# A change to a kernel

A Trainium2 kernel in Tile. Each change is traced through the code before it is run; then its result is given, and at the end why.

## The inputs

From the reference program:

~~~python
D_MODEL = 1024
BATCH = 1
SEQ = 1024
DEPTH = 1
DEC_BATCH = 8
DEC_SEQ = 4
PAST_LEN = 4096
PAGE_SIZE = 128
GDN_HEADS = 8
GDN_DK = 64
GDN_DV = 64
GDN_CONV = 4
GDN_CHUNK = 64
GDN_QK_DIM = GDN_HEADS * GDN_DK
GDN_V_DIM = GDN_HEADS * GDN_DV
GDN_CONV_DIM = 2 * GDN_QK_DIM + GDN_V_DIM
MLA_HEADS = 8
MLA_NOPE = 64
MLA_ROPE = 32
MLA_V = 64
MLA_KV_RANK = 128
MLA_Q_DIM = MLA_HEADS * (MLA_NOPE + MLA_ROPE)
ROPE_THETA = 10000.0
ATTN_Q_BLOCK = 128
MIX_WIDTH = GDN_V_DIM + MLA_HEADS * MLA_V
IN_SPLITS = (GDN_CONV_DIM, GDN_V_DIM, GDN_HEADS, GDN_HEADS, MLA_Q_DIM, MLA_KV_RANK, MLA_ROPE)
IN_DIM = sum(IN_SPLITS)
D_FF = 2816
N_MOD = 9
NORM_EPS = 1e-6
kernel_name = "hybrid_gdn_mla_macaron_adaln_step"
~~~

The reference program's inputs, by name, type and shape:

~~~text
x_prompt: float32 [1, 1024, 1024]
x_sample: float32 [8, 4, 1024]
cache_ckv: float32 [1, 320, 128, 128]
cache_krope: float32 [1, 320, 128, 32]
state_conv: float32 [1, 8, 3, 1536]
state_gdn: float32 [1, 8, 8, 64, 64]
page_table: int32 [8, 32]
c_prompt: float32 [1, 1024]
c_sample: float32 [8, 1024]
ada_w: float32 [1, 1024, 9216]
ada_b: float32 [1, 9216]
norm_ffn1: float32 [1, 1024]
ffn1_wi: float32 [1, 1024, 5632]
ffn1_wo: float32 [1, 2816, 1024]
norm_mix: float32 [1, 1024]
w_in: float32 [1, 1024, 2992]
gdn_conv_w: float32 [1, 4, 1536]
gdn_a_log: float32 [1, 8]
gdn_dt_bias: float32 [1, 8]
gdn_norm: float32 [1, 64]
mla_qn_norm: float32 [1, 64]
mla_qr_norm: float32 [1, 32]
mla_ckv_norm: float32 [1, 128]
mla_kr_norm: float32 [1, 32]
mla_kn_norm: float32 [1, 64]
mla_w_uk: float32 [1, 128, 8, 64]
mla_w_uv: float32 [1, 128, 8, 64]
w_out: float32 [1, 1024, 1024]
norm_ffn2: float32 [1, 1024]
ffn2_wi: float32 [1, 1024, 5632]
ffn2_wo: float32 [1, 2816, 1024]
~~~

## The kernel

This version passes the check below. Parts that the changes do not touch are left out, as marked.

~~~python
from contextlib import ExitStack
import numpy as np
import concourse.bass as bass
import concourse.tile as tile
from concourse import mybir
F32 = mybir.dt.float32
F32R = mybir.dt.float32r
I32 = mybir.dt.int32
AF = mybir.ActivationFunctionType
ALU = mybir.AluOpType
AX = mybir.AxisListType
PSUM = bass.MemoryType.PSUM
DRAM = bass.MemoryType.DRAM
P = 128
# ... lines 15 to 19 left out
NS = NSEQ * NQ
# ... lines 21 to 29 left out
CHUNKS = (2, 4, 4, 4, 4, 4)
# ... lines 31 to 37 left out
ORDER = "k0 k1 m0 m1 k2 k3 c0 I0 m2 m3 q0 m4 m5 z0 F0 q1 z1 q2 v0 q3 z2 v1 v2 v3 z3"
# ... lines 39 to 65 left out
    def tile(self, shape, dtype, tag, name):
        return self.pools[tag].tile(shape, dtype, tag=tag, name=name)
class Kernel:
    def __init__(self, tc, ins, outs, dbg=None):
# ... lines 70 to 72 left out
        self.wcount, self.logs, self.silus, self.marks = 0, None, [], {}
# ... lines 74 to 98 left out
    def mm3(self, out, whi, wlo, ahi, alo, first, last, **kw):
# ... lines 100 to 102 left out
        return nc.tensor.matmul(out, wlo, ahi, start=False, stop=last, **kw)
    def setup(self):
# ... lines 105 to 113 left out
        self.hp = self.pool("h", bufs=1, side="right")
        self.forms, self.stage = [None, None], {}
        self.slots = {f"{n}{b}": self.hp for b in range(NB) for n in ("hi", "lo")}
# ... lines 117 to 135 left out
    def load_xb(self, src, eng):
        for b in range(NB):
            eng.dma_start(out=self.xb[b].rearrange("p k t -> p (k t)"), in_=src[b])
# ... lines 139 to 143 left out
        out, at = [], c0
# ... lines 145 to 196 left out
    def ada(self, m0, nm, tp, ps, tag, places=()):
        nc = self.nc
        w = self.i["ada_w"][0]
        acc = ps.tile([P, 512], F32, tag=tag, name="ada")
# ... lines 201 to 211 left out
        for s in range(nk):
# ... lines 213 to 217 left out
            with self.tc.high_priority(AHEAD):
                with self.tc.issue_after(product(2).ins):
                    for j in (3, 0, 1):
                        self.marks["ada"] = product(j).ins
            yield
        row = self.slot(places[0], [P, KT * BW], F32, "adarow")[:, 0:512] if places else tp.tile([P, 512], F32, tag="adarow", name="adarow", bufs=1)
# ... lines 224 to 244 left out
    def norm_squares(self, b, tp, k=0, n=KT, eng=None):
# ... lines 246 to 248 left out
        for k in range(k, k + n, 2):
# ... lines 250 to 255 left out
            else:
                acc = self.nacc[b]
                for j in range(m):
                    self.marks["sq", b] = eng.tensor_tensor(out=acc, in0=acc, in1=sq[:, j], op=ALU.add).ins
    def later(self, n):
        return self.tc.high_priority(-n)
    def norm_sums(self, blocks, tp, ps, late=0):
        nc = self.nc
        W = BW // 4
        ss = ps.tile([P, 512], F32, tag="C", name="ss")
        n = 4 * len(blocks)
        for at, b in enumerate(blocks):
            with self.later(late):
                for q in range(4):
                    m = nc.tensor.matmul(ss[:W, 4 * at + q:4 * at + q + 1], self.nacc[b][:, q * W:(q + 1) * W], self.ones, start=True, stop=True)
            self.marks["ss", b] = m.ins
        v, r, t = (tp.tile([W, 4 * NB], F32, tag=n, name=n, bufs=3)[:, 0:n_] for n, n_ in (("nv", n), ("nr", n), ("nq", n)))
        with self.tc.high_priority(SOON):
            nc.vector.tensor_scalar(v, ss[:W, 0:n], 1.0 / D, EPS, ALU.mult, ALU.add)
            self.rsqrt_log(r, v, t) if self.logs else self.rsqrt(r, v, t)
        for at, b in enumerate(blocks):
            self.nr[b] = r[:, 4 * at:4 * at + 4]
    def norm_rows(self, b, ps, late, tag="C"):
# ... lines 279 to 283 left out
        self.marks["rb", b] = m.ins
# ... lines 285 to 301 left out
    def halve(self, hi, lo, src, eng):
        cast = self.nc.scalar.copy(hi, src)
        eng.tensor_tensor(out=lo, in0=src, in1=f(hi), op=ALU.subtract)
        return cast
    def norm_apply(self, b, mscale, mshift, tp, ps, late=0):
# ... lines 307 to 321 left out
            self.nc.vector.tensor_tensor(out=t[:, g], in0=self.xb[b][:, 4 * g:4 * g + 4, :], in1=rb.unsqueeze(1).to_broadcast([P, 4, BW]), op=ALU.mult)
    def chain(self, b, t, mscale, mshift, ps, late=0, staged=False, split=False, direct=False):
        nc = self.nc
        p = b // 2
        rb = None if staged else self.norm_rows(b, ps, late)
        if b % 2 == 0:
            self.forms[p] = {x: self.slot(t, [P, 2, 4, BW], F32R, x) for (x, *_), t in zip(PRODUCTS, TAGS[p]) if x != "T4" or not direct}
        F, q = self.forms[p], self.stage
        names = [f"B{g + 1}{b % 2 + 1}" for g in range(2)]
        halves = ((0, 2), (2, 2)) if split and b % 2 else ((0, 4),)
        for k0, nk in halves:
            for g, n in enumerate(names):
                q[n] = t[:, g]
                dve = range(4) if n == "B21" or direct and g else (1, 3) if len(halves) > 1 and g else ()
                with ExitStack() as e:
                    for cast in self.marks.get(("cast", b - 1), ()) if direct else ():
                        e.enter_context(self.tc.issue_after(cast))
                    self.normed(q[n], b, g, rb, mscale, mshift, dve, k0, nk)
                yield
        if b % 2 and not direct:
            yield from self.differences(p, q, halves)
            return
        if b % 2:
            F["B12"] = self.slot(TAGS[p][5], [P, 2, 4, BW], F32R, "B12")
        for n in names:
            cast = self.halve(F[n][:, 0], F[n][:, 1], q[n], nc.vector)
            if direct:
                self.marks.setdefault(("cast", b), []).append(cast.ins)
            yield
    def differences(self, p, q, halves=((0, 4),), direct=False):
        nc = self.nc
        F = self.forms[p]
        if direct:
            F["T4"] = self.slot(TAGS[p][5], [P, 2, 4, BW], F32R, "T4")
        def done(n, at, ks=slice(0, 4)):
            self.halve(F[n][:, 0, ks], F[n][:, 1, ks], q[at][:, ks], nc.vector)
        def minus(out, a, b, ks=slice(0, 4)):
            nc.vector.tensor_tensor(out=q[out][:, ks], in0=q[a][:, ks], in1=q[b][:, ks], op=ALU.subtract)
        for k0, nk in halves:
            ks = slice(k0, k0 + nk)
            minus("B11", "B12", "B11", ks)
            minus("B12", "B22", "B12", ks)
            yield
            done("T3", "B12", ks)
            yield
        minus("B12", "B22", "B11")
        yield
        done("T2", "B12")
        yield
        done("T1", "B11")
        yield
        minus("B21", "B21", "B12")
        yield
        done("T4", "B21")
        yield
        if not direct:
            done("B22", "B22")
            yield
    def residual(self, b, d, m, ps, tp):
        nc = self.nc
        x = self.xb[b]
        n = BW if b < NB - 1 else BW - NS
        nc.vector.scalar_tensor_tensor(out=x[:, d, :n], in0=ps[:, :n], scalar=self.modT[:, m, d, 0:1], in1=x[:, d, :n],
                                       op0=ALU.mult, op1=ALU.add)
        if n < BW:
            t = tp.tile([P, NS], F32, tag="rt", name="rt", bufs=2)
            nc.vector.tensor_tensor(out=t.rearrange("p (s q) -> p s q", q=NQ), in0=ps[:, n:BW].rearrange("p (s q) -> p s q", q=NQ),
                                    in1=self.modT[:, m, d, 1:].unsqueeze(2).to_broadcast([P, NSEQ, NQ]), op=ALU.mult)
            nc.vector.tensor_tensor(out=x[:, d, n:], in0=x[:, d, n:], in1=t, op=ALU.add)
    def ffn_weights(self, wi, ff, tp, direct=False):
        nc = self.nc
        F = wi.shape[1] // 2
        g = self.load_cols(wi, ff * P, P, tp.tile([P, KT, P], F32, tag="wg", name="wg", bufs=2) if tp else None)
        u = self.load_cols(wi, F + ff * P, P)
        A11, A12, A21, A22 = g[:, 0:4], g[:, 4:8], u[:, 0:4], u[:, 4:8]
        W = {}
        def part(n, src, eng):
            t = W[n] = self.wsp.tile([P, 2, 4, P], F32R, tag="w", name=n, bufs=self.wbufs)
            self.halve(t[:, 0], t[:, 1], src, eng)
        def tt(eng, out, a, b, op=ALU.subtract):
            eng.tensor_tensor(out=out, in0=a, in1=b, op=op)
        if direct:
            for n, src in (("A11", A11), ("A21", A21), ("A12", A12), ("A22", A22)):
                part(n, src, nc.gpsimd)
            return W
        part("A11", A11, nc.gpsimd)
        tt(nc.vector, A21, A11, A21)
        part("S3", A21, nc.vector)
        tt(nc.vector, A21, A22, A21)
        part("S2", A21, nc.vector)
        part("A12", A12, nc.gpsimd)
        tt(nc.gpsimd, A11, A21, A11, ALU.add)
        part("S1", A11, nc.gpsimd)
        part("A22", A22, nc.gpsimd)
        tt(nc.vector, A12, A12, A21)
        part("S4", A12, nc.vector)
        return W
    def ffn_direct(self, p, W, dst, ps, room):
        nc = self.nc
        B, F, G = {}, self.forms[p], {}
        for at, (x, w, bank, add) in enumerate(DIRECT):
            if not add:
                B[bank] = ps.tile([P, 512], F32, tag=f"{bank}{p}", name="p" + bank)[:, 0:BW]
            for k in range(4):
                self.mm3(B[bank], W[w][:, 0, k], W[w][:, 1, k], F[x][:, 0, k], F[x][:, 1, k], k == 0 and not add, k == 3 and add, skip_group_check=True)
            if add and w == "A12":
                t = room()
                nc.scalar.activation(t, B[bank], AF.Silu)
            elif add:
                nc.vector.tensor_tensor(out=t, in0=t, in1=B[bank], op=ALU.mult)
                c0 = 2 * BW * p + BW * (at > 4)
                nc.sync.dma_start(out=dst[:, c0:c0 + BW], in_=t)
            yield
    def ffn_pair(self, p, W, dst, tp, ps, products, early=None, gates={}):
        nc = self.nc
        T = lambda n: early[n] if not tp else tp.tile([P, self.ffn_tiles[n][0]], F32, tag=f"{n}{p}", name=n, bufs=self.ffn_tiles[n][1])
        tt = lambda out, a, b, op=ALU.add: nc.vector.tensor_tensor(out=out, in0=a, in1=b, op=op)
        sg, cc = T("sg"), T("cc")
        E = lambda n: early.tile([P, BW], F32, name=n) if early and tp else T(n)
        c1 = E("c1") if early else cc[:, BW:]
        B, F = {}, self.forms[p]
        for at, (x, w, bank, add) in enumerate(products):
            if not add:
                B[bank] = ps.tile([P, 512], F32, tag=f"{bank}{p}", name="p" + bank)[:, 0:BW]
            with ExitStack() as e:
                for m in [m for n, ms in gates.items() if n <= at for m in ms]:
                    e.enter_context(self.tc.issue_after(self.marks[m]))
                for k in range(4):
                    m = self.mm3(B[bank], W[w][:, 0, k], W[w][:, 1, k], F[x][:, 0, k], F[x][:, 1, k], k == 0 and not add, k == 3 and (add or x == "T2"),
                                 skip_group_check=True)
            if early:
                self.marks["first"] = m.ins
            if x == "B11":
                s1 = E("s1")
                nc.scalar.copy(s1, B["X"])
            elif x == "T2":
                u2, u3 = s1 if early else T("u2"), E("u3")
                tt(u2, s1, B["Y"])
                tt(u3, u2, B["Z"])
            elif x == "B21":
                nc.scalar.activation(sg[:, :BW], B["X"], AF.Silu)
            elif x == "T1":
                tt(c1, u3, B["Y"])
            elif x == "T4":
                tt(cc[:, :BW], u2, B["Z"])
            elif x == "B22":
                tt(u3, u2, B["Y"])
                self.silus[:] = [nc.scalar.activation(sg[:, BW:], u3, AF.Silu).ins]
                if early:
                    tt(cc[:, BW:], sg[:, BW:], c1, ALU.mult)
                    tt(cc[:, :BW], sg[:, :BW], cc[:, :BW], ALU.mult)
                else:
                    tt(cc, sg, cc, ALU.mult)
                nc.sync.dma_start(out=dst[:, 2 * BW * p:2 * BW * p + 2 * BW], in_=cc)
            yield
    def ffn_ahead(self, p, ff, W, ps, t, hook):
        E = lambda at, n: t[:, at * BW:(at + n) * BW]
        nc = self.nc
        run = {"s1": E(0, 1), "u3": E(1, 1), "c1": E(2, 1), "sg": E(3, 2), "cc": E(5, 2)}
        for _ in self.ffn_pair(p, W, self.act_d[ff], None, ps, FIRST, run):
            hook(1.45)
    def ffn_up(self, wi, tp, ps, hook=lambda us: None, first=None, early=None, gates=None, done=()):
        nf = wi.shape[1] // 2 // P
        self.ffn_tiles = {"cc": (2 * BW, 2), "sg": (2 * BW, 1), "u3": (BW, 1), "u2": (BW, 1), "s1": (BW, 1)}
        for p in range(2):
            for n, (w, bufs) in list(self.ffn_tiles.items())[::1 if p else -1]:
                tp.tile([P, w], F32, tag=f"{n}{p}", name=n, bufs=bufs)
# ... lines 489 to 499 left out
    def ffn_down(self, wo, mgate, tp, ap, ps, each, load):
# ... lines 501 to 509 left out
        for n in CHUNKS:
            last = n == CHUNKS[-1] and f0 + n == sum(CHUNKS)
            acts, ws = {}, {}
            def weights(half):
                ws[half] = []
                for f1 in range(f0, f0 + n, 2):
                    raw = self.wraw.tile([P, 2, 512], F32, tag="wraw", name="wraw")
                    nc.sync.dma_start(out=raw, in_=wo[f1 * P:(f1 + 2) * P, 512 * half:512 * half + 512].rearrange("(f p) c -> p f c", p=P))
                    hi, lo = self.split(raw, (2, 512))
                    ws[half] += [(hi[:, m], lo[:, m]) for m in range(2)]
# ... lines 520 to 540 left out
            if last:
                weights(0)
                weights(1)
            for b, half in ((b, half) for b in range(NB) for half in range(2)) if last else ((b, half) for half in range(2) for b in range(NB)):
                if half not in ws:
                    weights(half)
                if b not in acts:
                    features(b)
                for d in range(4):
                    po = ps.tile([P, 512], F32, tag="B", name="po")
                    for m, (hi, lo) in enumerate(ws[half]):
                        self.mm3(po[:, :BW], hi[:, d * P:(d + 1) * P], lo[:, d * P:(d + 1) * P], *acts[b][m], m == 0, m == n - 1)
                    self.residual(b, 4 * half + d, mgate, po, tp)
                    if last:
                        each(b, 4 * half + d)
# ... lines 556 to 587 left out
    def split_small(self, src, name, tmp, pool):
        nc = self.nc
        raw = tmp([P, 512], "sraw")
        nc.scalar.dma_start(out=raw, in_=src)
# ... lines 592 to 605 left out
        at = 0
# ... lines 607 to 617 left out
    def proj(self, evac, ps, post=None):
# ... lines 619 to 663 left out
    def rsqrt_log(self, y, v, t):
        nc = self.nc
        with self.tc.issue_after(self.logs):
# ... lines 667 to 669 left out
    def log_tables(self):
        with ExitStack() as e:
            for inst in self.silus:
                e.enter_context(self.tc.issue_after(inst))
# ... lines 674 to 681 left out
    def bcast_load(self, pool, src, n, name):
        t = pool.tile([P, n], F32, name=name)
        self.nc.scalar.dma_start(out=t, in_=src.rearrange("(o n) -> o n", o=1).to_broadcast([P, n]))
# ... lines 685 to 709 left out
        for cp in range(2):
# ... lines 711 to 722 left out
    def gates(self, row, mp, tp, ps):
# ... lines 724 to 762 left out
        for cp in range(2):
# ... lines 764 to 777 left out
        for hp in range(2):
            for cp in range(2):
                nc.scalar.activation(self.eglS[hp * 64:hp * 64 + 64, :, cp, :],
                                     pg[hp * 64:hp * 64 + 64, 2 + cp, :].rearrange("p (t q r) -> p t q r", q=4, r=2)[:, :, :, hp], AF.Exp)
        pb = ps.tile([P, 512], F32, tag="B", name="pb")
        bt = self.beta[:, 0:8, :].rearrange("p t h -> p (t h)")
        for cp in range(2):
# ... lines 785 to 929 left out
    def gdn_q(self, m, raw, tp, ps):
# ... lines 931 to 937 left out
        qd = self.scaled(tok, self.egc, m, y)
# ... lines 939 to 945 left out
        self.channels(qd, ps, yt)
# ... lines 947 to 1034 left out
        row = self.r(tp, [P, NT], "mqr")
# ... lines 1036 to 1080 left out
        row = self.r(rp, [P, NT], "ckr")
# ... lines 1082 to 1284 left out
    def scan_gen(self, early, tp, ps, tag):
        nc = self.nc
        S = tp.tile([P, 4, 64], F32, tag="S", name="S0", bufs=2)
        nc.vector.memset(S, 0.0)
        st = {}
        half = lambda x: slice(x * 64, x * 64 + 64)
        def prep(T):
            d = {}
            tt = early.tile([P, H, 64], F32, tag="sTT", name="sTT", bufs=2)
            tn = early.tile([P, H, 32], F32, tag="sTn", name="sTn", bufs=2)
            a21 = early.tile([P, H, 32], F32, tag="sA", name="sA", bufs=2)
            us = early.tile([P, H, 32], F32, tag="sU", name="sU", bufs=1)
            pU = ps.tile([P, H, 32], F32, tag=tag, name="pU")
            pV = ps.tile([P, H, 32], F32, tag=tag, name="pV")
            with nc.allow_non_contiguous_dma(reason="rows of 32 words"):
                for cp in range(2):
                    it = slice(cp * 64 + T * 8, cp * 64 + T * 8 + 8)
                    r0, r1 = slice(cp * 64, cp * 64 + 32), slice(cp * 64 + 32, cp * 64 + 64)
                    nc.sync.dma_start(out=tt[r0, :, 0:32], in_=self.t_d[it, 0].rearrange("h j i -> j h i"))
                    nc.sync.dma_start(out=tt[r1, :, 32:64], in_=self.t_d[it, 1].rearrange("h j i -> j h i"))
                    nc.sync.dma_start(out=tn[r0], in_=self.tn_d[it].rearrange("h j i -> j h i"))
                    nc.sync.dma_start(out=a21[r0], in_=self.a_d[r0, T, :, 32:64])
            r0, r1 = ([slice(cp * 64 + o, cp * 64 + o + 32) for cp in range(2)] for o in (0, 32))
            turns = [(h, cp) for h in range(H) for cp in range(2)]
            for h, cp in turns:
                nc.tensor.matmul(pU[r1[cp], h, :], a21[r0[cp], h, :], tn[r0[cp], h, :], start=True, stop=True)
            for cp in range(2):
                nc.vector.memset(tt[r1[cp], :, 0:32], 0.0)
                nc.vector.scalar_tensor_tensor(out=us[r1[cp]], in0=pU[r1[cp]], scalar=-1.0, in1=self.betaK[r1[cp], T, :].unsqueeze(2).to_broadcast([32, H, 32]), op0=ALU.mult, op1=ALU.mult)
            for h, cp in turns:
                nc.tensor.matmul(pV[r0[cp], h, :], us[r1[cp], h, :], tt[r1[cp], h, 32:64], start=True, stop=True)
            for cp in range(2):
                nc.scalar.copy(tt[r0[cp], :, 32:64], pV[r0[cp]])
            for n, src, bufs in (("kbe", self.kbe_d, 2), ("vb", self.vb_d, 2), ("kd", self.kd_d, 3), ("qk", self.qk_d, 3)):
                d[n] = (early if bufs == 2 else tp).tile([P, 512], F32, tag="s" + n, name="s" + n, bufs=bufs)
                nc.sync.dma_start(out=d[n], in_=src[T])
            d["qd"] = tp.tile([P, 4, P], F32, tag="sqd", name="sqd", bufs=3)
            nc.sync.dma_start(out=d["qd"], in_=self.qd_d[:, :, T * P:(T + 1) * P].rearrange("m p c -> p m c"))
            d["w"] = tp.tile([P, 2, 4, 64], F32, tag="sw", name="sw", bufs=2)
            for cp in range(2):
                pw = ps.tile([P, 4, 64], F32, tag=tag, name="pw")
                for h in range(H):
                    nc.tensor.matmul(pw[half(h % 2), h // 2, :], d["kbe"][half(cp), h * 64:h * 64 + 64], tt[half(cp), h, :], start=True, stop=True)
                nc.scalar.copy(d["w"][:, cp], pw)
            pu = ps.tile([P, H, 64], F32, tag=tag, name="pu")
            for h in range(H):
                for cp in range(2):
                    nc.tensor.matmul(pu[half(cp), h, :], tt[half(cp), h, :], d["vb"][half(cp), h * 64:h * 64 + 64], start=True, stop=True)
            for cp in range(2):
                for hp in range(2):
                    s = 2 * T + cp + hp
                    if s not in st:
                        st[s] = tp.tile([P, 4, 64], F32, tag="su", name="su", bufs=3)
                    nc.scalar.copy(st[s][half(cp)], pu[half(cp)].rearrange("p (q r) d -> p q r d", r=2)[:, :, hp, :])
            d["o"] = tp.tile([P, 4, 2, 64], F32, tag="so", name="so", bufs=3)
            return d
        ds, outs = {}, []
        def step():
            for g in list(outs):
                if next(g, self) is self:
                    outs.remove(g)
        for s in range(17):
            if s % 2 == 0 and s < 16:
                ds[s // 2] = prep(s // 2)
                yield
            act = [(hp, s - hp) for hp in range(2) if 0 <= s - hp < 16]
            allp = slice(0, P) if len(act) == 2 else None
            v = tp.tile([P, 4, 64], F32, tag="sv", name="sv", bufs=2)
            pv = ps.tile([P, 4, 64], F32, tag=tag, name="pv")
            both = [(ds[n // 2], n % 2, hp, q) for q in range(4) for hp, n in act]
            for d, cp, hp, q in both:
                nc.tensor.matmul(pv[half(cp), q, :], d["w"][half(hp), cp, q, :], S[half(hp), q, :], start=True, stop=True)
            rows = allp or half(act[0][1] % 2)
            nc.vector.tensor_tensor(out=v[rows], in0=st[s][rows], in1=pv[rows], op=ALU.subtract)
            last = S
            S = tp.tile([P, 4, 64], F32, tag="S", name="S", bufs=2)
            srows = allp or half(act[0][0])
            if not allp:
                other = half(1 - act[0][0])
                nc.vector.tensor_copy(S[other], last[other])
            nc.vector.tensor_tensor(out=S[srows], in0=last[srows], in1=self.eglK[srows, s, :].unsqueeze(2).to_broadcast([srows.stop - srows.start, 4, 64]), op=ALU.mult)
            pS = ps.tile([P, 4, 64], F32, tag=tag, name="pS")
            for d, cp, hp, q in both:
                h = 2 * q + hp
                nc.tensor.matmul(pS[half(hp), q, :], d["kd"][half(cp), h * 64:h * 64 + 64], v[half(cp), q, :], start=True, stop=True)
            nc.vector.tensor_tensor(out=S[srows], in0=S[srows], in1=pS[srows], op=ALU.add)
            po = ps.tile([P, 4, 64], F32, tag=tag, name="po1")
            for d, cp, hp, q in both:
                nc.tensor.matmul(po[half(cp), q, :], d["qd"][half(hp), q, cp * 64:cp * 64 + 64], last[half(hp), q, :], start=True, stop=True)
            for hp, n in act:
                nc.scalar.copy(ds[n // 2]["o"][half(n % 2), :, hp, :], po[half(n % 2)])
            po = ps.tile([P, 4, 64], F32, tag=tag, name="po2")
            for d, cp, hp, q in both:
                h = 2 * q + hp
                nc.tensor.matmul(po[half(cp), q, :], d["qk"][half(cp), h * 64:h * 64 + 64], v[half(cp), q, :], start=True, stop=True)
            for hp, n in act:
                o = ds[n // 2]["o"][half(n % 2), :, hp, :]
                nc.vector.tensor_tensor(out=o, in0=o, in1=po[half(n % 2)], op=ALU.add)
            yield
            step()
            if s % 2 == 0 and s > 0:
                T = s // 2 - 1
                outs.append(self.gdn_out(ds.pop(T)["o"].rearrange("p q r d -> p (q r d)"), P, T * P, tp, ps, tag))
                step()
            yield
        while outs:
            step()
            yield
        for hp in range(2):
            nc.sync.dma_start(out=self.o["new_gdn_prompt"][0, 0].rearrange("(q r) k v -> r k q v", r=2)[hp], in_=S[half(hp)])
    def gdn_sample(self, tp, ps, tag):
        nc, i = self.nc, self.i
        new = lambda b, name, *sh: self.hp.tile([P, KT * BW], F32, tag=f"lo{b}", name=name)[:, 0:int(np.prod(sh))].rearrange("p (a b) -> p a b", a=sh[0])
        S, t1, qk, sp = new(0, "gS", 64, 32), new(1, "gt", 64, 32), new(2, "gqk", 8, 256), new(3, "gsp", 2, 512)
        self.spare = [sp[:32, n].rearrange("p (s c) -> p s c", c=P) for n in range(2)]
        q, k = (qk[:, n].rearrange("p (t d) -> p t d", t=NQ) for n in range(2))
        v, o = (qk[:, n, 0:128].rearrange("p (t d) -> p t d", t=NQ) for n in (2, 3))
        be, al = (qk[:, n, 0:NQ] for n in (4, 5))
        vps = qk[:, 2, 128:192].rearrange("p (n d) -> p n d", d=32)
        for hf in range(2):
            r = slice(64 * hf, 64 * hf + 64)
            d3 = lambda w: self.smp_d[w].rearrange("t s (h d) -> (s h) t d", d=64)
            nc.sync.dma_start(out=q[r], in_=d3(0))
            nc.sync.dma_start(out=k[r], in_=d3(1))
            nc.sync.dma_start(out=v[r], in_=d3(2)[:, :, 32 * hf:32 * hf + 32])
            with nc.allow_non_contiguous_dma(reason="one word per token"):
                nc.sync.dma_start(out=be[r], in_=self.smps_d[0].rearrange("t s h -> (s h) t"))
                nc.sync.dma_start(out=al[r], in_=self.smps_d[1].rearrange("t s h -> (s h) t"))
            nc.sync.dma_start(out=S[r], in_=i["state_gdn"][0].rearrange("s h k v -> (s h) k v")[:, :, 32 * hf:32 * hf + 32])
        yield
        mul = lambda out, a, b, op=ALU.mult: self.pieces(max(1, int(np.prod(out.shape[1:])) // 512), out, a, b, op)
        def sums(out):
            n = 32
            while n > 1:
                mul(t1[:, 0:n], t1[:, 0:n], t1[:, n:2 * n], ALU.add)
                n //= 2
                if n == 16:
                    yield
            mul(out, t1[:, 0], t1[:, 1], ALU.add)
        for t in range(NQ):
            kb = k[:, t, :].unsqueeze(2).to_broadcast([P, 64, 32])
            mul(S, S, al[:, t:t + 1].unsqueeze(2).to_broadcast([P, 64, 32]))
            yield
            mul(t1, S, kb)
            yield
            vp = vps[:, t % 2]
            yield from sums(vp)
            mul(vp, v[:, t, :], vp, ALU.subtract)
            mul(vp, vp, be[:, t:t + 1].to_broadcast([P, 32]))
            yield
            mul(t1, kb, vp.unsqueeze(1).to_broadcast([P, 64, 32]))
            yield
            mul(S, S, t1, ALU.add)
            yield
            mul(t1, S, q[:, t, :].unsqueeze(2).to_broadcast([P, 64, 32]))
            yield
            yield from sums(o[:, t, :])
            yield
        for hf in range(2):
            r = slice(64 * hf, 64 * hf + 64)
            nc.sync.dma_start(out=self.o["new_gdn_sample"][0].rearrange("s h k v -> (s h) k v")[:, :, 32 * hf:32 * hf + 32], in_=S[r])
            nc.sync.dma_start(out=self.smpo_d.rearrange("t s (h d) -> (s h) t d", d=64)[:, :, 32 * hf:32 * hf + 32], in_=o[r])
        os_ = qk[:NS, 6:8].rearrange("p a b -> p (a b)")
        nc.sync.dma_start(out=os_, in_=self.smpo_d.rearrange("t s c -> s t c"))
        yield from self.gdn_out(os_, NS, NP, tp, ps, tag)
    def mla_prompt_gen(self, tp, ps):
        nc = self.nc
        scale = 96 ** -0.5
        new = lambda shape, name: tp.tile(shape, F32R, name=name)
        for tag, n, dt in (("phi", 4, F32R), ("plo", 4, F32R), ("pf", 2, F32)):
            tp.tile([P, 512], dt, tag=tag, name=tag, bufs=n)
        va = [(new([P, 8, P], f"vhi{r}"), new([P, 8, P], f"vlo{r}")) for r in range(2)]
        tp.tile([P, 512], F32, tag="rl", name="rl", bufs=1)
        tp.tile([P, 8, 64], F32, tag="vld", name="vld", bufs=1)
        one = tp.tile([P, 512], F32, tag="rc", name="one1", bufs=2)
        nc.gpsimd.memset(one, 1.0)
        zero = tp.tile([P, 512], F32, tag="rc", name="zero1", bufs=2)
        nc.gpsimd.memset(zero, 0.0)
        tp.tile([P, 8, 96], F32, tag="mtok", name="mtok", bufs=2)
        spare = [self.hp.tile([P, KT * BW], F32R, tag=f"lo{b}", name=f"qk{b}") for b in range(3)]
        spare = [new([104, NP], f"qk{n}") for n in (3, 4)] + [t[:104, c:c + NP] for t in spare for c in (0, NP)]
        qk = [{n: spare.pop(0) for n in ("khi", "klo", "qhi", "qlo")} for r in range(2)]
# ... lines 1467 to 1470 left out
        def prep(h):
            T = qk[h % 2]
            toks = {}
            for n, src in (("q", self.qc_d), ("k", self.kc_d)):
                toks[n] = tp.tile([P, 8, 96], F32, tag="mtok", name="mtok", bufs=2)
                nc.sync.dma_start(out=toks[n], in_=src[:, :, h * 96:(h + 1) * 96].rearrange("t p c -> p t c"))
# ... lines 1477 to 1522 left out
        def pv(h, qc, k, off, hi, lo):
# ... lines 1524 to 1526 left out
            last = k == ORDER[qc][-1]
            self.mm3(pas[h, qc][:, off:], vhi[:, k], vlo[:, k], hi[:, off:], lo[:, off:], k == 0, last)
            if last:
# ... lines 1530 to 1554 left out
        ORDER = ((0, 3, 2, 1), (0, 7, 6, 5, 1, 2, 3, 4))
        def products(h):
            T = qk[h % 2]
# ... lines 1558 to 1588 left out
    def sample_gen(self, tp, ps):
# ... lines 1590 to 1592 left out
        B = lambda shape, name: ps.tile(shape, F32, tag="B", name=name)
# ... lines 1594 to 1681 left out
        def half(s, g, pS, ss):
            if g == 0:
                scs[s] = T([P, 2, 512], "sc", tag="sc", bufs=1)
                for j in range(4):
                    nc.gpsimd.tensor_copy(qrb[s % 2][32 * j:32 * j + 32, j, :], qr[:, s].rearrange("p h q -> p (h q)"))
            sc = scs[s][:, g]
            nc.scalar.copy(sc, pS)
            rs = T([P, P], "rsk", tag="rsk", bufs=1)
            self.pow_rs(rs, ss, P, 1.0 / 64, tp, bufs=1)
            for _ in range(HLAG[0]):
                yield
            rx = T([P, 4, P], "rx", tag="rx", bufs=1)
            nc.scalar.copy(rx.rearrange("p j (a q) -> p (j a) q", q=NQ), rs.unsqueeze(2).to_broadcast([P, P, NQ]))
            krt = krs[2 * s + g].rearrange("p (j m) d -> p j (m d)", m=4)
            pK = B([P, 512], "pkt")
            for j in range(4):
                nc.tensor.transpose(pK[:, j * P:(j + 1) * P], krt[:, j], self.ident)
            kT = T([P, 512], "krT", tag="krT", bufs=1)
            nc.scalar.copy(kT, pK)
            yield
            pR = B([P, 512], "psr")
            for j in range(4):
                nc.tensor.transpose(pR[:, j * P:(j + 1) * P], rx[:, j], self.ident)
            for _ in range(HLAG[1]):
                yield
            nc.vector.tensor_tensor(out=sc, in0=sc, in1=pR, op=ALU.mult)
            pE = B([P, 512], "pse")
            nc.tensor.matmul(pE, qrb[s % 2].rearrange("p j a -> p (j a)"), kT, start=True, stop=True)
            nc.vector.tensor_tensor(out=sc, in0=sc, in1=pE, op=ALU.add)
            yield
            if g == 1:
                yield from soft(s)
# ... lines 1714 to 1811 left out
        for n in range(8 * NSEQ + 1):
# ... lines 1813 to 1831 left out
            if prev is not None:
# ... lines 1833 to 1850 left out
                if m == 3:
                    beside.append(half(s, g, pS, ss))
# ... lines 1853 to 1856 left out
        po = B([P, 4, NS], "pjo")
        for h in range(H):
            nc.tensor.matmul(po[64 * (h % 2):64 * (h % 2) + 64, h // 2, :], jn["wuv"][:, h * 64:h * 64 + 64],
                             jn["cx"][:, h].rearrange("p s q -> p (s q)"), start=True, stop=True)
        for v, off, n in self.mix_at(slice(4, 8), slice(0, P), NP, NS):
            nc.vector.tensor_copy(v, po[:, :, off:off + n])
# ... lines 1863 to 1873 left out
    def mixer_heads(self):
# ... lines 1875 to 1878 left out
        with tc.tile_pool(reuse_waits="tile", name="mc", bufs=1) as mc:
            raw = mc.tile([P, 3, P], F32, name="mraw")
            for n, src in enumerate(("k_causal", "k_causalT", "k_nident")):
                nc.scalar.dma_start(out=raw[:, n, :], in_=i[src])
# ... lines 1883 to 1893 left out
            with tc.tile_pool(reuse_waits="tile", name="sq", bufs=1, side="right") as sq, tc.tile_pool(reuse_waits="tile", name="psq", bufs=PSQ, space=PSUM) as pq:
# ... lines 1895 to 1898 left out
                with tc.tile_pool(reuse_waits="tile", name="se", bufs=1) as se, tc.tile_pool(reuse_waits="tile", name="sc", bufs=1) as sp, tc.tile_pool(reuse_waits="tile", name="pss", bufs=SCB, space=PSUM) as ps:
                    with tc.manual_schedule(engines={getattr(mybir.EngineType, e) for e in MY}):
                        self.together([(self.scan_gen(se, sp, ps, "S"), 1), (self.gdn_sample(sp, ps, "S"), RATIO[2])], (smp, RATIO[1]))
                    for _ in smp:
                        pass
    def mixer_out(self, tp, tn, ps, then, ahead):
        nc, wo = self.nc, self.i["w_out"][0]
        parts = [self.mix_split(b) for b in range(NB)]
        def product(b, d, w):
            po = ps.tile([P, 512], F32, tag="B", name="po")
            for k in range(KT):
                self.mm3(po[:, :BW], w[0][:, k, :], w[1][:, k, :], parts[b][0][:, k, :], parts[b][1][:, k, :], k == 0, k == KT - 1)
            self.residual(b, d, 5, po, tp)
        load = lambda d: self.split(self.load_cols(wo, d * P, P), (KT, P))
        side = iter(())
        for h in range(2):
            pair = (2 * h, 2 * h + 1)
            for d in range(KT - 2 * h):
                w = load(d)
                for b in pair:
                    product(b, d, w)
                    if d % 2:
                        self.norm_squares(b, tn, d - 1, 2, nc.gpsimd)
                    next(side, None)
            if h == 0:
                self.norm_sums(pair, tn, ps)
                side = then(0, then(1, iter(())))
        ws = [load(KT - 2)]
        raw, t = self.load_cols(wo, (KT - 1) * P, P), self.slot("lo1", [P, KT * BW], F32R, "wlast")
        ws.append([t[:, n * D:n * D + D].rearrange("p (k c) -> p k c", k=KT) for n in range(2)])
        self.halve(*ws[1], raw, nc.vector)
        ahead()
        for b in pair:
            for n, w in enumerate(ws):
                product(b, KT - 2 + n, w)
                next(side, None)
                self.norm_squares(b, tn, KT - 2 + n, 1, nc.vector)
            self.norm_sums([b], tn, ps)
            side = then(b, side)
        for _ in side:
            pass
def _consts():
    p = np.arange(P)
    e = lambda a: np.ascontiguousarray(a, dtype=np.float32)
    same = p[:, None] // 64 == p[None] // 64
    d = {"k_ident": e(np.eye(P)), "k_sel16": e(16.0 * (p[None] // 16 == np.arange(8)[:, None])), "k_mod16": e((p % 16)[:, None]),
         "k_lcum": e(same & (p[:, None] <= p[None])), "k_ball": e(same), "k_lm": e(p[:, None] % 64 <= np.arange(64)[None]),
         "k_causal": e(np.where(p[None] <= p[:, None], 0.0, -1e30)), "k_causalT": e(np.where(p[None] >= p[:, None], 0.0, -1e30)),
         "k_low": e(np.tril(np.ones((32, 32))).reshape(1, 1024)), "k_nident": e(-np.eye(P)), "k_eye8": e(np.eye(8)),
         "k_nmask": e(np.where(np.arange(NQ)[None] <= np.arange(NS)[:, None] % NQ, 0.0, -1e30)),
         "k_seq": e(np.arange(NS)[:, None] // NQ == np.arange(NSEQ)[None]), "k_sel32": e(p[:, None] % 32 == np.arange(32)[None])}
    inv = np.float32(10000.0) ** (-np.arange(16, dtype=np.float32) / np.float32(16))
    pos = np.concatenate([np.arange(NP), PAST + np.arange(P) % NQ]).astype(np.float32)
    ang = pos[:, None] * inv[None]
    d["k_rope"] = e(np.concatenate([np.cos(ang), np.sin(ang)], 1).reshape(NTL, P, 32).transpose(1, 0, 2))
    return d
def body(tc, ins, outs):
    k = Kernel(tc, ins, outs)
    nc = tc.nc
    def run(gen):
        for _ in gen:
            pass
    def places(*tags):
        return [k.slot(t, [P, 2, 4, BW], F32, "st") for t in tags]
    def banks(e, name, **tags):
        return Banks(**{t: e.enter_context(tc.tile_pool(reuse_waits="tile", name=name + t, bufs=n, space=PSUM)) for t, n in tags.items()})
    DOWN = {"B": 6, "C": 2}
    UP = {"X0": 1, "Y0": 1, "Z0": 1, "X1": 1, "Y1": 1, "Z1": 1, "C": 2}
    def pool(name, **kw):
        return tc.tile_pool(reuse_waits="tile", name=name, bufs=1, **kw)
    with k.ctx:
        k.setup()
        k.dram()
        with k.weights():
            with k.extra(), pool("tf") as early:
                up = ExitStack()
                with k.residents(), pool("tn") as tn, pool("t0") as tp:
                    with ExitStack() as pse:
                        ps = banks(pse, "ps0", **DOWN)
                        k.small_vectors(ps, "C")
                        k.load_x(("hi0", "lo0", "hi1", "lo1", "hi2"), ps)
                        ada = k.ada(0, 2, tp, ps, "C", ("lo3", "hi3", "e0", "e1", "e2", "e3", "e4", "e5"))
                        for _ in range(KT):
                            next(ada)
                        for b in range(NB):
                            k.norm_squares(b, tn, eng=nc.vector)
                            if b == 1:
                                k.norm_sums((0, 1), tn, ps)
                        with tc.issue_after(k.marks["ada"]):
                            k.norm_sums((2, 3), tn, ps)
                        ts = places("hi0", "lo0")
                        k.staged(0, ts[0], ps)
                        with tc.issue_after(k.marks["sq", NB - 1]):
                            k.staged(1, ts[1], ps)
                        W = k.ffn_weights(ins["ffn1_wi"][0], 0, None, True)
                        run(ada)
                        stages = []
                        for b in range(NB):
                            t = ts[b] if b < 2 else places(f"x{b - 2}")[0]
                            run(k.chain(b, t, 1, 0, ps, staged=b < 2, direct=True))
                            k.store_xb(k.x0_d, b)
                            stages.append(dict(k.stage))
                    ps = banks(up, "ps1", **UP)
                    credit, bg = [0.0], []
                    def hook(us):
                        credit[0] += us
                        while credit[0] > 0 and bg:
                            next(bg[0], None)
                            credit[0] -= PACE
                    ring = [early.tile([P, BW], F32, name=f"ring{n}") for n in range(3)]
                    turn = iter((0, 1, 2, 0))
                    for p in range(2):
                        for _ in k.ffn_direct(p, W, k.act_d[0], ps, lambda: ring[next(turn)]):
                            pass
                    W = k.ffn_weights(ins["ffn1_wi"][0], 1, None)
                    run(k.differences(0, stages[1], direct=True))
                    k.ffn_ahead(0, 1, W, ps, k.slot("x2", [P, KT * BW], F32, "sums"), hook)
                    run(k.differences(1, stages[3], direct=True))
                with up, pool("t1") as tp, pool("tk") as tk:
                    def background():
                        k.key_tables(tk, ps, "C")
                        yield from k.ada(2, 1, tk, ps, "C")
                        for m in (3, 5, 7):
                            yield from k.ada(m, 2, tk, ps, "C")
                        raw = k.bcast_load(tk, ins["gdn_a_log"][0], H, "g_alog")
                        nc.scalar.activation(k.alog, raw, AF.Exp)
                    bg.append(background())
                    k.ffn_up(ins["ffn1_wi"][0], tp, ps, hook, W, done=((0, 0), (1, 0), (0, 1)))
                    run(bg[0])
            with k.residents(), ExitStack() as pse, pool("a1", side="right") as a0, pool("b1", side="right") as a1, pool("tn1") as tn:
                ps = banks(pse, "ps2", **DOWN)
                before = []
                def each(b, d):
                    if (b, d) == (NB - 1, 3):
                        k.mixer_start()
                    if d % 2:
                        k.norm_squares(b, tn, d - 1, 2, nc.vector if b == NB - 1 else nc.gpsimd)
                    if b and d == 1:
                        k.norm_sums([b - 1], tn, ps)
                    if b and d == 5:
                        before.append(k.norm_apply(b - 1, 4, 3, tn, ps))
                    if d == KT - 1:
                        k.store_xb(k.x1_d, b)
                        if b == NB - 1:
                            k.norm_sums([b], tn, ps, LATE[0])
                            before.append(k.norm_apply(b, 4, 3, tn, ps, LATE[1]))
                    for g in before:
                        if b < NB - 1 or d == KT - 1:
                            run(g)
                        else:
                            next(g, None)
                k.log_tables()
                k.ffn_down(ins["ffn1_wo"][0], 2, tn, (a0, a1), ps, each, lambda: k.load_xb(k.x0_d, nc.scalar))
                k.logs = None
            heads = ExitStack()
            k.keep = heads.enter_context(pool("keep", side="right"))
            with tc.manual_schedule(engines={getattr(mybir.EngineType, e) for e in MW}):
                k.mixer_in()
        with heads:
            k.mixer_heads()
        with k.weights():
            with k.extra(), pool("tf2") as early:
                with k.residents(), ExitStack() as pse, pool("tn2") as tn:
                    ps = banks(pse, "ps3", **DOWN)
                    k.load_xb(k.x1_d, nc.sync)
                    def then(b, side):
                        if b:
                            yield from side
                        yield from k.chain(b, places(("lo0", "hi0", "x0", "x1")[b])[0], 7, 6, ps, split=b == NB - 1)
                        k.store_xb(k.x2_d, b)
                        if not b:
                            yield from side
                    ready = []
                    k.mixer_out(tn, tn, ps, then, lambda: ready.append(k.ffn_weights(ins["ffn2_wi"][0], 0, None)))
# ... lines 2073 to 2075 left out
            with k.residents(), ExitStack() as pse, pool("a2", side="right") as a0, pool("b2", side="right") as a1, pool("tn3") as tn:
# ... lines 2077 to 2082 left out
                k.ffn_down(ins["ffn2_wo"][0], 8, tn, (a0, a1), ps, finished, lambda: k.load_xb(k.x2_d, nc.scalar))
# ... lines 2084 to 2090 left out
def kernel(**inputs):
# ... lines 2092 to 2100 left out
    for n, shape in _OUTS.items():
        outs[n] = nc.dram_tensor(n, shape, F32, kind="ExternalOutput").ap()
# ... lines 2103 to 2106 left out
~~~

## The check

Each version is built for the chip and then run in the instruction-level simulator with its race detector on. The run must end, and the outputs must be finite and agree with the reference within bounds. A version can fail by a data race, a semaphore race, a deadlock, NaN or inf, wrong values, a read of memory that it has not written, or a refusal by the build. The simulator fills memory that was never written with NaN and refuses most reads of bytes that still belong to an earlier tile. Tile gives a tile its slot at its first write; tiles of one tag take their slots in the order in which the code first writes them, while other ready work may be reordered; a deadlock over slots is found when the kernel is built. The race detector takes semaphore waits and drains, with what follows from them, as order. Queue order serves between TensorE's matmuls and transposes, except in the row-tile case below; on another engine it does not order a compute instruction's write after an earlier compute instruction's read, whatever the distance. It also counts as data races, when nothing orders them, two engines on one PSUM bank and 32-partition quadrant, reads included; two matmuls from different row tiles of one tiling mode into one bank and quadrant; and two Pool instructions in which different Q7 cores both read or both write the same 16 partitions, the cores being counted from each operand's start partition. A wait on an engine's compute instruction covers its earlier compute instructions. Most reads of SBUF or PSUM bytes last written under another tensor's name are refused, padding included.

## Change 1, to the kernel above

~~~diff
--- before.py
+++ after.py
@@ -1368,18 +1368,14 @@
                 h = 2 * q + hp
                 nc.tensor.matmul(pS[half(hp), q, :], d["kd"][half(cp), h * 64:h * 64 + 64], v[half(cp), q, :], start=True, stop=True)
             nc.vector.tensor_tensor(out=S[srows], in0=S[srows], in1=pS[srows], op=ALU.add)
-            po = ps.tile([P, 4, 64], F32, tag=tag, name="po1")
+            po = ps.tile([P, 4, 64], F32, tag=tag, name="po")
             for d, cp, hp, q in both:
-                nc.tensor.matmul(po[half(cp), q, :], d["qd"][half(hp), q, cp * 64:cp * 64 + 64], last[half(hp), q, :], start=True, stop=True)
+                nc.tensor.matmul(po[half(cp), q, :], d["qd"][half(hp), q, cp * 64:cp * 64 + 64], last[half(hp), q, :], start=True, stop=False, skip_group_check=True)
+            for d, cp, hp, q in both:
+                h = 2 * q + hp
+                nc.tensor.matmul(po[half(cp), q, :], d["qk"][half(cp), h * 64:h * 64 + 64], v[half(cp), q, :], start=False, stop=True, skip_group_check=True)
             for hp, n in act:
                 nc.scalar.copy(ds[n // 2]["o"][half(n % 2), :, hp, :], po[half(n % 2)])
-            po = ps.tile([P, 4, 64], F32, tag=tag, name="po2")
-            for d, cp, hp, q in both:
-                h = 2 * q + hp
-                nc.tensor.matmul(po[half(cp), q, :], d["qk"][half(cp), h * 64:h * 64 + 64], v[half(cp), q, :], start=True, stop=True)
-            for hp, n in act:
-                o = ds[n // 2]["o"][half(n % 2), :, hp, :]
-                nc.vector.tensor_tensor(out=o, in0=o, in1=po[half(n % 2)], op=ALU.add)
             yield
             step()
             if s % 2 == 0 and s > 0:
~~~

### Trace

1. The diff has one hunk in `scan_gen`, inside `for s in range(17)`.
 - The tile `po1` becomes `po`, still `[P, 4, 64]` F32 under `tag=tag` ("S"): 1024 bytes per partition, one bank.
 - The `qd` products change to `start=True, stop=False, skip_group_check=True`.
 - The `qk` products now go into the same `po` with `start=False, stop=True`, straight after the `qd` loop.
 - One `nc.scalar.copy` now evacuates the sum into `ds[n // 2]["o"]`.
 - The `po2` tile and the VectorE `tensor_tensor` adding it to `o` are removed.

2. Slots. Each trip previously first-wrote pv, pS, po1 and po2 under tag "S"; now it writes pv, pS and po. One fewer allocation in the same order cannot make a new cycle, because the `po` accessors depend on `v`, `last`, `qd` and `qk`, all written earlier in the trip. The value of `SCB` is left out, but demand only falls.

3. Removed waits. The VectorE add waited on the ScalarE copy into `o` and on the `po2` products. Its consumer, `gdn_out` on `ds.pop(T)["o"]`, now depends on the ScalarE copy alone, and Tile tracks that access. At s=0 only `half(0)` of `po` is written, and `po[half(n % 2)]` reads only that half, so no unwritten PSUM is read.

4. Partitions and row tiles by hand. Loop 1 takes its operands at `half(hp)` and writes `po[half(cp)]`; loop 2 takes them at `half(cp)` and writes `po[half(cp)]`. The contraction is 64 rows, so the start partition of the operands sets the row tile.
 - s=0: act=[(0,0)], cp=0. Loop 1: rows 0 to output 0. Loop 2: rows 0 to output 0. The row tile is the same.
 - s=1: act=[(0,1),(1,0)]. For hp=0, cp=1, loop 1 goes from rows 0–63 to partitions 64–127, while loop 2 goes from rows 64–127 to partitions 64–127. For hp=1, cp=0, loop 1 goes from rows 64–127 to partitions 0–63, and loop 2 from rows 0–63 to partitions 0–63. The row tiles differ on the same bank and quadrants.
 - s=2: (0,2) has cp=0 and (1,1) has cp=1; hp equals cp, so they match.
 - s=15: (0,15) has cp=1 and (1,14) has cp=0; they cross again.
 - s=16: act=[(1,15)], cp=1; the row tiles match.
 Every odd s therefore crosses.

5. Does anything order the crossing writes? At s=1 loop 1 ends with q=3, hp=0 then hp=1, and loop 2 begins with q=0, hp=0: rows 64–127 into partitions 64–127. Its inputs are `d["qk"]` (a DMA) and `v` (VectorE, already awaited by the pS products). No instruction of another engine reads `po` between the loops, so no wait on loop 1's products arises. Tile gives two TensorE instructions queue order only, and the check does not accept that across row tiles. The Trainium skill's PSUM page says two TensorE writes from different row tiles of one tiling mode into one bank and quadrant raise a collision, or silently wrong sums, and that software must synchronise them. The deleted `po2` tile kept these two row tiles in different live tiles, hence different banks.

6. Do other products in the scan mix rows on one output half? pv: `half(hp)` to `half(cp)`, one row tile per output half. pS: `half(cp)` to `half(hp)`, likewise one each. pU: `r0[cp]` to `r1[cp]`, and pV: `r1[cp]` to `r0[cp]`, likewise one each. pw: a separate tile per cp. pu: `half(cp)` to `half(cp)`. None mixes them; `po` is the only place.

7. Is the accumulation itself right? Within loop 1, q=0 writes columns 0–63 of `half(cp)` with `start=True`; q=1 then starts into the same half. By the Trainium skill's PSUM rules, `first_mm` clears the written bits of the whole 2 KiB bank over the written quadrants, so q=0's bits go clear. After q=3 only columns 192–255 keep set bits. Loop 2 with `start=False` then overwrites q=0, 1 and 2 and adds only for q=3. Heads 0–5 lose their `qd` contribution from the carried state: finite and wrong, from the first trips where `last` is nonzero. `skip_group_check=True` leaves the group check no reason to refuse overlapping groups.

8. Operand legality: lhsT, rhs and output shapes are unchanged, all F32, and the ScalarE read of PSUM into SBUF is as before.

9. Weighing. Two faults stand: the cross-row-tile writes into one bank and quadrant at every odd s, and the cleared bits losing three quarters of the `qd` terms. The first is met during the run at s=1; the second shows only when outputs are compared. The expected first failure is a data race, with wrong values behind it.

Verdict before the run: it fails with a data race (chance of passing: 2 in 100).

### Result

The version failed with a data race.

~~~text
PsumBankConflict: PSUM bank conflict (core 0): PE WRITE(po_19398) and the earlier PE WRITE(po_19398) both use PSUM bank 6, partitions 64-95, and nothing orders them: the earlier instruction is PE instruction #11385 and engine PE is only synchronized with PE instructions through #11362. PSUM collision: two Tensor Engine matmuls from different row tiles (stationary operands at SBUF partitions 0 and 64, tiling mode 64x64) write the same PSUM bank quadrant (partitions 64-127 and 64-127) without ordering. The PE array runs different row tiles of one tiling mode concurrently; on trn2 this is NRT error 1004 (PSUM_COLLISION) at 4 or more fp32 columns per matmul and silently wrong sums at 1-2 columns.
Prior Instruction I-19405 :  PE Matmult out=[dt.float32@po_19398_set+16576:[[256, 64], [1, 64]]] in=[dt.float32@S_19266_set+192:[[256, 64], [1, 64]], dt.float32@sqd_19161_set+448:[[512, 64], [1, 64]]] start_tensor_calc=True stop_tensor_calc=False tile_size=(64, 64) tile_position=(0, 64) 
Current Instruction I-19407 :  PE Matmult out=[dt.float32@po_19398_set+16384:[[256, 64], [1, 64]]] in=[dt.float32@sv_19375_set+16384:[[256, 64], [1, 64]], dt.float32@sqk_19159_set+32768:[[512, 64], [1, 64]]] start_tensor_calc=False stop_tensor_calc=True tile_size=(64, 64) tile_position=(64, 64) 
~~~

## Trying a fix

Step 5 found this fault: I-19405 (PE #11385) is the `qd` product for q=3, hp=0 at row tile 0, I-19407 the first `qk` product at row tile 64, both on partitions 64-127 of `po_19398` in bank 6. Step 7's cleared bits need mending too.

~~~diff
--- before.py
+++ after.py
@@ -1353,6 +1353,10 @@
             pv = ps.tile([P, 4, 64], F32, tag=tag, name="pv")
             both = [(ds[n // 2], n % 2, hp, q) for q in range(4) for hp, n in act]
+            po = ps.tile([P, 4, 64], F32, tag=tag, name="po")
             for d, cp, hp, q in both:
-                nc.tensor.matmul(pv[half(cp), q, :], d["w"][half(hp), cp, q, :], S[half(hp), q, :], start=True, stop=True)
+                lead = nc.tensor.matmul(po[half(cp), q, :], d["qd"][half(hp), q, cp * 64:cp * 64 + 64], S[half(hp), q, :], start=q == 0, stop=False, skip_group_check=True)
+            with self.tc.issue_after(lead.ins):
+                for d, cp, hp, q in both:
+                    nc.tensor.matmul(pv[half(cp), q, :], d["w"][half(hp), cp, q, :], S[half(hp), q, :], start=True, stop=True)
             rows = allp or half(act[0][1] % 2)
             nc.vector.tensor_tensor(out=v[rows], in0=st[s][rows], in1=pv[rows], op=ALU.subtract)
@@ -1369,7 +1373,4 @@
                 nc.tensor.matmul(pS[half(hp), q, :], d["kd"][half(cp), h * 64:h * 64 + 64], v[half(cp), q, :], start=True, stop=True)
             nc.vector.tensor_tensor(out=S[srows], in0=S[srows], in1=pS[srows], op=ALU.add)
-            po = ps.tile([P, 4, 64], F32, tag=tag, name="po")
-            for d, cp, hp, q in both:
-                nc.tensor.matmul(po[half(cp), q, :], d["qd"][half(hp), q, cp * 64:cp * 64 + 64], last[half(hp), q, :], start=True, stop=False, skip_group_check=True)
             for d, cp, hp, q in both:
                 h = 2 * q + hp
~~~

The `qd` products now precede `pv`. VectorE waits for `pv` before writing `v`, and the `qk` products wait for `v`, so the row tiles are ordered. Only q=0 starts each output half; the later columns overwrite on clear bits, then all four q accumulate. New risks are `po` holding a tag "S" slot while `pv` and `pS` need one, with `SCB` unseen, and `issue_after` inside the manual schedule. Both look smaller than the gain. Chance of passing: 84 in 100.

The patched version passed the check.

The run confirms the cure: at odd `s` the `qk` products now follow the `qd` products through VectorE's `v`. `start=q == 0` keeps the earlier columns' bits. The hunk was not run without `issue_after` or with the old flags, so no run shows the need for either, though the zero-region rule calls for the new flags; nor was it run on a chip. It gives up a later `po`: its slot is held across `pv` and `pS`, and `pv` now issues behind `d["qd"]`'s load.

## Why change 1 failed

The deciding rule is in the check and on the Trainium skill's PSUM page: matmuls from different row tiles of one tiling mode must not write one bank and quadrant unordered. Before the change, `po1` and `po2` were separate tiles, so each took one row tile per output half. A chip would be harmed: each output is 64 fp32 columns, which the message and that page put at error 1004. The cleared written bits would also give wrong sums there (not run).

The trace in hindsight. The forecast was right, by the reported cause. Step 4 decided it, by listing row and output halves per trip, with step 5 showing that nothing orders the two loops. The result settles the ordering question of step 5. It does not settle step 7: the lost `qd` terms of heads 0–5 follow from the zero-region rule, but no run kept the old flags with the race gone. The patched version still accumulates in PSUM and avoids that fault by starting each output half only at q=0. Step 2 is wrong in one detail: `last` was written in the trip before, and at odd `s` `d["qd"]` and `d["qk"]` were loaded in an earlier trip, so not all of these are written in the same trip. All are still written before `po`, so its conclusion stands. It noted that `SCB` is left out; the patched version builds although its `po` is held for longer.

To carry over. When two matmul loops are merged into one PSUM tile, compare for each trip the stationary operand's start partition with the output's partitions in both loops. Where different row tiles meet on one output quadrant, look for a wait through another engine that orders them. Also check whether several `start=True` groups share a bank and quadrant before a later `start=False` product.
